# Two layers of feed-forward and mixed SSM, attention and spatial-gating blocks

A Trainium2 kernel in Tile, and a series of changes to it. Each change is traced through the code, then its result is given.

The kernel runs two layers over 256 tokens kept as two residual tiles `h[t]`; each layer is a feed-forward, a mixer with state-space, attention and spatial-gating branches, and a second feed-forward. Weights stream as [128, 1024] blocks through 4 `raw` slots, are split into F32R high and low parts in 10 `whi`/`wlo` slots, and each product is three matmuls accumulated in a PSUM `acc` tile. Evacuation and elementwise work are Python generators that `tick` steps once per matmul unit, or that `finish` drives to their end. Activations live in 19 `b4` slots and 6 `b2` slots, and transposes and small products pass through 2 `tr` slots of PSUM. Tile derives the waits on data from the reads and writes of tiles, and the order of the code fixes the order in which tiles of one tag take slots.

## The inputs

The reference program's inputs, by name, type and shape:

~~~text
x: float32 [1, 256, 1024]
ffn1_pre_g: float32 [2, 1024]
ffn1_w_gu: float32 [2, 1024, 5632]
ffn1_w_down: float32 [2, 2816, 1024]
ffn1_post_g: float32 [2, 1024]
mix_pre_g: float32 [2, 1024]
w_in: float32 [2, 1024, 10768]
conv_w: float32 [2, 4, 1536]
conv_b: float32 [2, 1536]
dt_bias: float32 [2, 16]
a_log: float32 [2, 16]
d_skip: float32 [2, 16]
ssm_norm_g: float32 [2, 1024]
sgu_ln_g: float32 [2, 1024]
sgu_ln_b: float32 [2, 1024]
sgu_w: float32 [2, 8, 128, 128]
sgu_b: float32 [2, 8, 128]
p_attn: float32 [2, 1024, 1024]
p_ssm: float32 [2, 1024, 1024]
p_sgu: float32 [2, 1024, 1024]
w_out: float32 [2, 1024, 1024]
mix_post_g: float32 [2, 1024]
ffn2_pre_g: float32 [2, 1024]
ffn2_w_gu: float32 [2, 1024, 5632]
ffn2_w_down: float32 [2, 2816, 1024]
ffn2_post_g: float32 [2, 1024]
~~~

## The kernel

This version passes the check below.

~~~python
from contextlib import ExitStack
import numpy as np
import concourse.bass as bass
import concourse.tile as tile
from concourse import mybir
from concourse._compat import with_exitstack
F32 = mybir.dt.float32
BF16 = mybir.dt.bfloat16
F32R = mybir.dt.float32r
AF = mybir.ActivationFunctionType
ALU = mybir.AluOpType
AX = mybir.AxisListType
P = 128
L = 2
S = 256
NT = S // P
D = 1024
KD = D // P
FF = 2816
KF = FF // P
NH = 8
HD = 128
SH = 16
SP = 64
SG = 2
CT = 12
EPS = 1e-6
NEG = -1e30
C_GELU = 0.7978845608028654
A_GELU = 0.044715
FCH = [512] * 5 + [256]
C_ID, C_TRI, C_MASK, C_D0, C_D1, C_N = 0, 128, 256, 384, 512, 768
G_F1, G_MX, G_F2, G_SSM, G_CW, G_CB, G_SB, G_N = 0, 8, 16, 24, 32, 80, 92, 100
RAW, SPLIT, HOLD, LEAD, NEAR = 4, 10, 6, 2, 3
B4, B2 = 19, 6
@with_exitstack
def trunk(ctx, tc, a):
    nc = tc.nc
    V, A, G, T = nc.vector, nc.scalar, nc.gpsimd, nc.tensor
    cst = ctx.enter_context(tc.tile_pool(name="cst", bufs=1))
    ring = ctx.enter_context(tc.tile_pool(name="ring", bufs=1))
    big = ctx.enter_context(tc.tile_pool(name="big", bufs=1))
    sm = ctx.enter_context(tc.tile_pool(name="sm", bufs=2))
    psum = ctx.enter_context(tc.tile_pool(name="psum", bufs=1, space=bass.MemoryType.PSUM))
    ctx.enter_context(tc.manual_schedule())
    def b4(name, shape=(P, 1024), dt=F32):
        return big.tile(list(shape), dt, name=name, tag="b4", bufs=B4)
    def b2(name, shape=(P, 512), dt=F32):
        return big.tile(list(shape), dt, name=name, tag="b2", bufs=B2)
    def acc(name):
        return psum.tile([P, 512], F32, name=name, tag="acc", bufs=6)
    def accs(name):
        slots = {}
        def dst(key, t):
            if (key, t) not in slots:
                slots[key, t] = acc(name)
            return slots[key, t]
        return slots, dst
    def tr(name):
        return psum.tile([P, 512], F32, name=name, tag="tr", bufs=2)
    def small(name, n, dt=F32, bufs=2):
        return sm.tile([P, n], dt, name=name, tag=name, bufs=bufs)
    con = cst.tile([P, C_N], F32, name="con")
    par = cst.tile([P, L, G_N], F32, name="par")
    h = [cst.tile([P, D], F32, name=f"h{t}") for t in range(NT)]
    nc.scalar.dma_start(con, a["con"])
    nc.scalar.dma_start(par, a["par"].rearrange("l p g -> p l g"))
    for t in range(NT):
        nc.sync.dma_start(h[t], a["x"][t * P:(t + 1) * P, :])
    ident, tri, mask = (con[:, o:o + P] for o in (C_ID, C_TRI, C_MASK))
    alibi = [con[:, C_D0:C_D1], con[:, C_D1:C_N]]
    hpar = cst.tile([P, L, 3, SH], F32, name="hpar")
    nc.gpsimd.dma_start(hpar, bass.AP(tensor=a["hpar"].tensor, offset=a["hpar"].offset,
                                      ap=[[0, P], [1, L * 3 * SH]]))
    ones = cst.tile([P, P], F32, name="ones")
    G.memset(ones, 1.0)
    nhalf = cst.tile([P, 1], F32, name="nhalf")
    G.memset(nhalf, -0.5)
    trir = cst.tile([P, P], F32R, name="trir")
    def row(name, l, width=D):
        t = b4(f"row_{name}{l}")
        src = a[name]
        nc.sync.dma_start(t[:, :width], bass.AP(tensor=src.tensor, offset=src.offset + l * width,
                                                  ap=[[0, P], [1, width]]))
        return t
    tasks = []
    def spawn(g, wait=0):
        e = [g, wait, False]
        tasks.append(e)
        return e
    def step(e):
        try:
            e[1] = next(e[0]) or 0
        except StopIteration:
            e[2] = True
            tasks.remove(e)
    def tick():
        for e in list(tasks):
            if e[2]:
                continue
            if e[1] > 0:
                e[1] -= 1
            else:
                step(e)
    def finish(*es):
        for e in es:
            while not e[2]:
                step(e)
    blocks = []
    for l in range(L):
        for n in range(44):
            blocks.append(a["gu1"][l, n])
        for n in range(KF):
            blocks.append(a["dn1"][l, n])
        for n in range(84 + 32):
            blocks.append(a["mix"][l, n])
        for n in range(44):
            blocks.append(a["gu2"][l, n])
        for n in range(KF):
            blocks.append(a["dn2"][l, n])
    NB = len(blocks)
    raws, parts = {}, {}
    todo = []
    def load(i):
        if i < NB:
            raws[i] = ring.tile([P, 1024], F32, name="raw", tag="raw", bufs=RAW)
            nc.sync.dma_start(raws[i], blocks[i])
    def split(i):
        if i >= NB:
            return
        hi = ring.tile([P, 1024], F32R, name="whi", tag="whi", bufs=SPLIT)
        lo = ring.tile([P, 1024], F32R, name="wlo", tag="wlo", bufs=SPLIT)
        w = raws.pop(i)
        A.copy(hi, w)
        V.tensor_tensor(lo, w, hi.bitcast(F32), op=ALU.subtract)
        parts[i] = (hi, lo)
        load(i + RAW)
    def done(i):
        del parts[i]
        todo.append(i + SPLIT)
    def need(i):
        while i not in parts:
            split(todo.pop(0))
    lead = [0]
    chains = [0]
    def pump():
        tick()
        if todo and (chains[0] == 0 or todo[0] - lead[0] <= NEAR):
            split(todo.pop(0))
    pos = [0]
    def unit(i, t, items, xh, xl, dst):
        hi, lo = parts[i]
        for k, off, n, key, first, last in items:
            o = dst(key, t)[:, :n]
            T.matmul(o, xh(k, t), hi[:, off:off + n], start=first, stop=False)
            T.matmul(o, xh(k, t), lo[:, off:off + n], start=False, stop=False)
            T.matmul(o, xl(k, t), hi[:, off:off + n], start=False, stop=last)
    def gemm(items, xh, xl, dst, head=0, tail=0, on_done=None):
        n = len(items)
        i0 = pos[0]
        pos[0] += n
        order = [(j, t, items[j]) for j in range(head, n - tail) for t in range(NT)]
        def by_tile(lo, hi):
            keys = sorted({it[3] for j in range(lo, hi) for it in items[j]})
            out = []
            for t in range(NT):
                if t == 0:
                    out += [(j, t, [it for it in items[j] if it[3] == key]) for key in keys for j in range(lo, hi)]
                else:
                    out += [(j, t, items[j]) for j in range(lo, hi)]
            return [p for p in out if p[2]]
        order = by_tile(0, head) + order + by_tile(n - tail, n)
        final = {j: n_ for n_, (j, _, _) in enumerate(order)}
        for n_, (j, t, part) in enumerate(order):
            need(i0 + j)
            lead[0] = max(lead[0], i0 + j)
            unit(i0 + j, t, part, xh, xl, dst)
            if final[j] == n_:
                done(i0 + j)
            if on_done is not None:
                for it in part:
                    if it[5]:
                        on_done(it[3], t)
            pump()
    def chunk(key, kt=KD, n=512):
        per = 1024 // n
        return [[(b * per + j, j * n, n, key, b * per + j == 0, b * per + j == kt - 1) for j in range(per)]
                for b in range(kt // per)]
    def rsqrt(ss, name, scale, eps=EPS, coef=1.0):
        ss = list(ss)
        v = small(name + "v", 1)
        G.tensor_scalar(v, ss[0], scale / coef ** 2, eps / coef ** 2, op0=ALU.mult, op1=ALU.add)
        if len(ss) > 1:
            G.tensor_scalar(v, ss[1], scale / coef ** 2, v, op0=ALU.mult, op1=ALU.add)
        r = small(name, 1, bufs=4)
        G.tensor_tensor(r, v, nhalf, op=ALU.pow)
        return r
    def sumsq(src, name):
        ss = small(name, 1, bufs=6)
        junk = b2("junk", (P, src.shape[-1]), BF16)
        A.activation(junk, src, AF.Square, accum_out=ss)
        return ss
    def to_parts(src, hi, lo, gcol=None, scale=None):
        for q in range(2):
            ps = tr("xtr")
            for j in range(4):
                k = q * 4 + j
                T.transpose(ps[:, j * P:(j + 1) * P], src[:, k * P:(k + 1) * P], ident)
            if gcol is None:
                o_h, o_l = (x[:, q * 4:q * 4 + 4, :] for x in (hi, lo))
                p3 = ps.rearrange("p (k t) -> p k t", k=4)
                if scale is None:
                    A.copy(o_h, p3)
                    V.tensor_tensor(o_l, p3, o_h.bitcast(F32), op=ALU.subtract)
                else:
                    A.activation(o_h, p3, AF.Copy, scale=scale)
                    V.scalar_tensor_tensor(o_l, p3, scale, o_h.bitcast(F32), op0=ALU.mult, op1=ALU.subtract)
            else:
                o_h, o_l = (x[:, q * 4:q * 4 + 4, :] for x in (hi, lo))
                xg = b2("xg", (P, 4, P))
                V.tensor_tensor(xg, ps.rearrange("p (k t) -> p k t", k=4),
                                gcol[:, q * 4:q * 4 + 4, None].to_broadcast([P, 4, P]), op=ALU.mult)
                A.copy(o_h, xg)
                V.tensor_tensor(o_l, xg, o_h.bitcast(F32), op=ALU.subtract)
            yield 0
    class XT:
        def __init__(self, name):
            self.hi, self.lo = {}, {}
            self.name = name
        def new(self, t):
            self.hi[t] = b4(f"{self.name}h{t}", (P, KD, P), F32R)
            self.lo[t] = b4(f"{self.name}l{t}", (P, KD, P), F32R)
            return self.hi[t], self.lo[t]
        def h(self, k, t):
            return self.hi[t][:, k, :]
        def l(self, k, t):
            return self.lo[t][:, k, :]
    def pre(t, x, r2, gcol):
        yield from to_parts(h[t], *x.new(t), gcol=gcol)
        yield 1
        r2[t] = rsqrt([sumsq(h[t], "s2")], "r2", 1.0 / D)
    class After:
        def __init__(self, slots, nxt):
            self.slots, self.nxt, self.ready, self.tasks = slots, nxt, set(), {}
        def __call__(self, key, t):
            self.ready.add((key, t))
            if t not in self.tasks:
                self.tasks[t] = spawn(self.run(t, *self.nxt))
        def run(self, t, grow, coef, x, r2, gcol, out):
            ss, pg = [], []
            for q in range(2):
                while (q, t) not in self.ready:
                    yield 0
                ss.append(sumsq(self.slots[q, t], "s1"))
                g = b2("pg")
                V.tensor_tensor(g, self.slots[q, t], grow[:, q * 512:q * 512 + 512], op=ALU.mult)
                pg.append(g)
                if q == 1:
                    chains[0] += 1
            r = rsqrt(ss, "r1", 1.0 / D, coef=coef)
            for q in range(2):
                c = slice(q * 512, q * 512 + 512)
                V.scalar_tensor_tensor(h[t][:, c], pg[q], r, h[t][:, c], op0=ALU.mult, op1=ALU.add)
                if out is not None:
                    nc.sync.dma_start(out[t * P:(t + 1) * P, c], h[t][:, c])
            if out is None:
                yield LEAD
                yield from to_parts(h[t], *x.new(t), gcol=gcol)
            chains[0] -= 1
            if out is None:
                yield 1
                r2[t] = rsqrt([sumsq(h[t], "s2")], "r2", 1.0 / D)
    def ffn(x, r2, nxt):
        hT = {}
        es = {}
        def evac(c, t, g, u, w):
            s = b2("silu")
            A.activation(s[:, :w], g[:, :w], AF.Silu, scale=r2[t])
            while u() is None:
                yield 0
            hh = b2("hh")
            V.scalar_tensor_tensor(hh[:, :w], u()[:, :w], r2[t], s[:, :w], op0=ALU.mult, op1=ALU.mult)
            yield 3
            n = w // P
            pt = tr("htr")
            for j in range(n):
                T.transpose(pt[:, j * P:(j + 1) * P], hh[:, j * P:(j + 1) * P], ident)
            if c not in hT:
                hT[c] = (b4("hTh", (P, NT, 4, P), F32R), b4("hTl", (P, NT, 4, P), F32R))
            hi, lo = (z[:, t, :n, :] for z in hT[c])
            p3 = pt[:, :w].rearrange("p (k t) -> p k t", k=n)
            A.copy(hi, p3)
            V.tensor_tensor(lo, p3, hi.bitcast(F32), op=ALU.subtract)
        def gated(c, w):
            slots, dst = accs("gu")
            full = {}
            def on_done(key, t):
                if key == 0:
                    es[c, t] = spawn(evac(c, t, slots[0, t], lambda: full.get(t), w))
                else:
                    full[t] = slots[1, t]
            gemm(chunk(0, n=w) + chunk(1, n=w), x.h, x.l, dst, head=HOLD if c == 0 else 0, on_done=on_done)
        for c, w in enumerate(FCH):
            gated(c, w)
        items = [[(k, 512 * j, 512, j, k == 0, k == KF - 1) for j in range(2)] for k in range(KF)]
        def hx(i):
            def get(k, t):
                finish(es[k // 4, t])
                return hT[k // 4][i][:, t, k % 4, :]
            return get
        slots, dst = accs("dn")
        after = After(slots, nxt)
        gemm(items, hx(0), hx(1), dst, tail=HOLD, on_done=after)
        return after.tasks
    def dt_weights(l):
        raw = small("dtraw", KD * SH, bufs=1)
        nc.sync.dma_start(raw, a["wdt"][l])
        yield 20
        hi, lo = small("dthi", KD * SH, F32R, 1), small("dtlo", KD * SH, F32R, 1)
        V.tensor_copy(hi, raw)
        V.tensor_tensor(lo, raw, hi.bitcast(F32), op=ALU.subtract)
        wdt[l] = hi, lo
    wdt = {}
    def spatial_weights(l):
        ws = b4("wsp", (P, 8, P))
        nc.sync.dma_start(ws, a["sgw"][l].rearrange("g j i -> j g i"))
        yield 10
        G.tensor_tensor(ws, ws, tri[:, None, :].to_broadcast([P, 8, P]), op=ALU.mult)
        wsp[l] = ws
    wsp = {}
    def mixer(l, x, r2, nxt):
        pl = par[:, l, :]
        def project(name, head=0, nch=1):
            slots, dst = accs(name)
            items = []
            for c in range(nch):
                items += chunk(c)
            gemm(items, x.h, x.l, dst, head=head)
            return [[slots[c, t] for t in range(NT)] for c in range(nch)]
        halfr, rq = {}, {}
        def factors():
            for t in range(NT):
                halfr[t] = small("halfr", 1, bufs=4)
                G.tensor_scalar(halfr[t], r2[t], 0.5, 0.0, op0=ALU.mult, op1=ALU.add)
                rq[t] = small("rq", 1, bufs=4)
                G.tensor_scalar(rq[t], r2[t], float(HD) ** -0.5, 0.0, op0=ALU.mult, op1=ALU.add)
        def tokens(ps, scales, name):
            out = []
            for t in range(NT):
                o = b2(name)
                A.activation(o, ps[t], AF.Copy, scale=scales[t])
                out.append(o)
            return out
        def transposed(toks, place, eng):
            for t in range(NT):
                ps = tr("ctr")
                for j in range(4):
                    T.transpose(ps[:, j * P:(j + 1) * P], toks[t][:, j * P:(j + 1) * P], ident)
                p3 = ps.rearrange("p (k t) -> p k t", k=4)
                if eng == "a":
                    A.copy(place(t), p3)
                else:
                    V.tensor_copy(place(t), p3)
                yield 0
        xs = {}
        bc = {}
        st = {}
        def conv(c, ps):
            toks = tokens(ps, r2, "xtok")
            xpad = b4("xpad", (P, 4, 260))
            G.memset(xpad[:, :, 0:3], 0.0)
            yield 2
            yield from transposed(toks, lambda t: xpad[:, :, 3 + t * P:3 + (t + 1) * P], "a")
            o = b4("conv", (P, 4, S))
            w = lambda j, k: pl[:, G_CW + 4 * (4 * c + j) + k:G_CW + 4 * (4 * c + j) + k + 1]
            for j in range(4):
                ct = 4 * c + j
                A.activation(o[:, j, :], xpad[:, j, 3:3 + S], AF.Identity, scale=w(j, 3),
                             bias=pl[:, G_CB + ct:G_CB + ct + 1])
            for jj in (0, 2):
                for k in range(3):
                    for j in (jj, jj + 1):
                        V.scalar_tensor_tensor(o[:, j, :], xpad[:, j, k:k + S], w(j, k), o[:, j, :],
                                               op0=ALU.mult, op1=ALU.add)
                yield 1
            oT = b4("convs", (P, 4, S))
            A.activation(oT, o, AF.Silu)
            yield 5
            if c < 2:
                for t in range(NT):
                    if t not in xs:
                        xs[t] = b4(f"xs{t}")
                    pt = tr("xstr")
                    for j in range(4):
                        T.transpose(pt[:, j * P:(j + 1) * P], oT[:, j, t * P:(t + 1) * P], ident)
                    A.copy(xs[t][:, 512 * c:512 * c + 512], pt)
                    yield 0
            else:
                bc["T"] = oT
                pt = tr("btr")
                for g in range(SG):
                    T.transpose(pt[:, g * P:(g + 1) * P], oT[:, g, 0:P], ident)
                bc["b"] = b2("btok", (P, SG * P))
                A.copy(bc["b"], pt[:, :SG * P])
        def dt_task(wdt):
            hi, lo = wdt
            ps = tr("dtps")
            for t in range(NT):
                o = ps[:, t * SH:(t + 1) * SH]
                for k in range(KD):
                    c = slice(k * SH, (k + 1) * SH)
                    T.matmul(o, x.h(k, t), hi[:, c], start=k == 0, stop=False)
                    T.matmul(o, x.h(k, t), lo[:, c], start=False, stop=False)
                    T.matmul(o, x.l(k, t), hi[:, c], start=False, stop=k == KD - 1)
            n = NT * SH
            v = small("dtv", n)
            for t in range(NT):
                V.scalar_tensor_tensor(v[:, t * SH:(t + 1) * SH], ps[:, t * SH:(t + 1) * SH], r2[t],
                                       hpar[:, l, 0, :], op0=ALU.mult, op1=ALU.add)
            av = small("dtav", n)
            V.scalar_tensor_tensor(av, v, -1.0, v, op0=ALU.mult, op1=ALU.max)
            e = small("dte", n)
            A.activation(e, av, AF.Exp, scale=-1.0)
            den = small("dtden", n)
            V.tensor_scalar(den, e, 2.0, None, op0=ALU.add)
            V.reciprocal(den, den)
            z = small("dtz", n)
            V.tensor_tensor(z, e, den, op=ALU.mult)
            z2 = small("dtz2", n)
            V.tensor_tensor(z2, z, z, op=ALU.mult)
            p = small("dtp", n)
            V.tensor_scalar(p, z2, 1.0 / 17, None, op0=ALU.mult)
            yield 0
            for m in (15, 13, 11, 9, 7, 5, 3):
                V.scalar_tensor_tensor(p, p, 1.0 / m, z2, op0=ALU.add, op1=ALU.mult)
            V.scalar_tensor_tensor(p, p, 1.0, z, op0=ALU.add, op1=ALU.mult)
            V.tensor_scalar(v, v, 0.0, None, op0=ALU.max)
            dt = small("dt", n)
            V.scalar_tensor_tensor(dt, p, 2.0, v, op0=ALU.mult, op1=ALU.add)
            ea = small("ea", SH)
            A.activation(ea, hpar[:, l, 1, :], AF.Exp)
            dta = small("dta", n)
            d3 = lambda q: q.rearrange("p (t h) -> p t h", t=NT)
            V.scalar_tensor_tensor(d3(dta), d3(dt), -1.0, ea[:, None, :].to_broadcast([P, NT, SH]),
                                   op0=ALU.mult, op1=ALU.mult)
            dh, dl = small("dtah", n, F32R), small("dtal", n, F32R)
            V.tensor_copy(dh, dta)
            V.tensor_tensor(dl, dta, dh.bitcast(F32), op=ALU.subtract)
            yield 3
            pa = tr("acs")
            T.matmul(pa[:, 0:n], tri, dta, start=True, stop=True)
            T.matmul(pa[:, n:n + SH], ones, dta[:, 0:SH], start=True, stop=True)
            nacs = small("nacs", n)
            V.tensor_scalar(nacs, pa[:, 0:n], -1.0, None, op0=ALU.mult)
            eac = small("eac", SH)
            A.activation(eac, pa[:, SH:n], AF.Exp)
            dec = small("dec", SH)
            V.tensor_tensor(dec, pa[:, n:n + SH], nacs[:, 0:SH], op=ALU.add)
            A.activation(dec, dec, AF.Exp)
            V.tensor_tensor(dec, dec, dt[:, 0:SH], op=ALU.mult)
            st.update(dt=dt, dh=dh, dl=dl, nacs=nacs, eac=eac, dec=dec)
        zs = {}
        def z_evac(c, ps):
            for t in range(NT):
                if t not in zs:
                    zs[t] = b4(f"zs{t}")
                A.activation(zs[t][:, 512 * c:512 * c + 512], ps[t], AF.Silu,
                             scale=r2[t])
            yield 0
        h3 = lambda q, n=SH: q.rearrange("p (h e) -> p h e", h=n)
        def ssd(ysx, rs):
            bT = lambda g, t: bc["T"][:, g, t * P:(t + 1) * P]
            cT = lambda g, t: bc["T"][:, 2 + g, t * P:(t + 1) * P]
            xdt = {}
            for t in range(NT):
                xdt[t] = b4(f"xdt{t}")
                G.tensor_tensor(h3(xdt[t]), h3(xs[t]),
                                st["dt"][:, t * SH:(t + 1) * SH, None].to_broadcast([P, SH, SP]), op=ALU.mult)
            xw = b4("xw")
            G.tensor_tensor(h3(xw), h3(xs[0]), st["dec"][:, :, None].to_broadcast([P, SH, SP]), op=ALU.mult)
            pc = tr("cb")
            for t in range(NT):
                for g in range(SG):
                    T.matmul(pc[:, (2 * t + g) * P:(2 * t + g + 1) * P], bT(g, t), cT(g, t), start=True, stop=True)
            cb = b2("cbt")
            A.copy(cb, pc)
            yield 1
            y = {}
            for t in range(NT):
                y[t] = b4(f"y{t}")
                G.tensor_tensor(h3(y[t]), h3(xs[t]), hpar[:, l, 2, :, None].to_broadcast([P, SH, SP]),
                                op=ALU.mult)
            ws = {}
            def weights(t, q):
                pb = tr("seg")
                for j in range(4):
                    c = t * SH + q * 4 + j
                    o = pb[:, j * P:(j + 1) * P]
                    T.matmul(o, st["dh"][:, c:c + 1].to_broadcast([P, P]), trir, start=True, stop=False)
                    T.matmul(o, st["dl"][:, c:c + 1].to_broadcast([P, P]), trir, start=False, stop=True)
                w = b2("ssw", (P, 4, P))
                V.tensor_tensor(w, pb.rearrange("p (h i) -> p h i", h=4),
                                mask[:, None, :].to_broadcast([P, 4, P]), op=ALU.add)
                for j in range(4):
                    c = t * SH + q * 4 + j
                    A.activation(w[:, j, :], w[:, j, :], AF.Exp, bias=st["nacs"][:, c:c + 1])
                cc = 2 * t + q // 2
                V.tensor_tensor(w, w, cb[:, None, cc * P:(cc + 1) * P].to_broadcast([P, 4, P]), op=ALU.mult)
                ws[t, q] = w
            state = b4("state")
            for t in range(NT):
                for g in range(SG):
                    weights(t, 2 * g)
                    yield 1
                    weights(t, 2 * g + 1)
                    if t == 0:
                        pst = tr("state")
                        T.matmul(pst, bc["b"][:, g * P:(g + 1) * P], xw[:, 512 * g:512 * g + 512],
                                 start=True, stop=True)
                        A.copy(state[:, 512 * g:512 * g + 512], pst)
                    yield 3
                    c = slice(512 * g, 512 * g + 512)
                    py = tr("yd")
                    for q in (2 * g, 2 * g + 1):
                        for j in range(4):
                            hh = q * 4 + j
                            T.matmul(py[:, (hh - 8 * g) * SP:(hh - 8 * g + 1) * SP], ws[t, q][:, j, :],
                                     xdt[t][:, hh * SP:(hh + 1) * SP], start=True, stop=True)
                        ws.pop((t, q))
                    V.tensor_tensor(y[t][:, c], py, y[t][:, c], op=ALU.add)
                    if t == 1:
                        po = tr("yo")
                        T.matmul(po, cT(g, 1), state[:, c], start=True, stop=True)
                        tmp = b2("yo")
                        V.tensor_tensor(h3(tmp, 8), h3(po, 8),
                                        st["eac"][:, 8 * g:8 * g + 8, None].to_broadcast([P, 8, SP]), op=ALU.mult)
                        V.tensor_tensor(y[t][:, c], y[t][:, c], tmp, op=ALU.add)
                    V.tensor_tensor(y[t][:, c], y[t][:, c], zs[t][:, c], op=ALU.mult)
                rs[t] = rsqrt([sumsq(y[t], "sy")], "rs", 1.0 / D, coef=0.5)
                yield 3
                yield from to_parts(y[t], *ysx.new(t), gcol=pl[:, G_SSM:G_SSM + 8])
        qk = {}
        def qk_evac(which, c, ps):
            toks = tokens(ps, rq if which == "q" else r2, "qtok")
            o = b4(f"{which}T", (P, 4, S))
            qk[which, c] = o
            yield 2
            yield from transposed(toks, lambda t: o[:, :, t * P:(t + 1) * P], "v")
        vv = {}
        def v_evac(c, ps):
            for t in range(NT):
                if t not in vv:
                    vv[t] = b4(f"v{t}")
                A.activation(vv[t][:, 512 * c:512 * c + 512], ps[t], AF.Copy, scale=r2[t])
            yield 0
        def attention(yax):
            for t in range(NT):
                n = (t + 1) * P
                per = 512 // n
                sc = {}
                mx = small("mx", NH)
                for g in range(2):
                    sc[g] = b4("sc", (P, 4, n))
                    for u in range(0, 4, per):
                        ps = tr("qk")
                        for j in range(per):
                            hh = u + j
                            T.matmul(ps[:, j * n:(j + 1) * n], qk["q", g][:, hh, t * P:(t + 1) * P],
                                     qk["k", g][:, hh, 0:n], start=True, stop=True)
                        for j in range(per):
                            hh = u + j
                            V.scalar_tensor_tensor(sc[g][:, hh, :], alibi[t], 2.0 ** -(4 * g + hh + 1),
                                                   ps[:, j * n:(j + 1) * n], op0=ALU.mult, op1=ALU.add)
                        yield 0
                    V.reduce_max(mx[:, 4 * g:4 * g + 4], sc[g], axis=AX.X)
                nmx = small("nmx", NH)
                V.tensor_scalar(nmx, mx, -1.0, None, op0=ALU.mult)
                den = small("den", NH)
                for g in range(2):
                    for j in range(4):
                        c = slice(4 * g + j, 4 * g + j + 1)
                        A.activation(sc[g][:, j, :], sc[g][:, j, :], AF.Exp, bias=nmx[:, c], accum_out=den[:, c])
                    yield 0
                rden = small("rden", NH)
                V.reciprocal(rden, den)
                ya = b4("ya")
                for g in range(2):
                    yield 1
                    pts = {}
                    for k in range(t + 1):
                        pt = tr("ptr")
                        for j in range(4):
                            T.transpose(pt[:, j * P:(j + 1) * P], sc[g][:, j, k * P:(k + 1) * P], ident)
                        pts[k] = b2("pT", (P, 4, P))
                        A.copy(pts[k], pt.rearrange("p (h q) -> p h q", h=4))
                        yield 0
                    yield 1
                    po = tr("pv")
                    for j in range(4):
                        hh = 4 * g + j
                        for k in range(t + 1):
                            T.matmul(po[:, j * P:(j + 1) * P], pts[k][:, j, :], vv[k][:, hh * HD:(hh + 1) * HD],
                                     start=k == 0, stop=k == t)
                    V.tensor_tensor(h3(ya[:, 512 * g:512 * g + 512], 4), h3(po, 4),
                                    rden[:, 4 * g:4 * g + 4, None].to_broadcast([P, 4, HD]), op=ALU.mult)
                yield 2
                yield from to_parts(ya, *yax.new(t))
        uu, vg = {}, {}
        def gelu_evac(store, name, c, ps):
            for t in range(NT):
                if t not in store:
                    store[t] = b4(f"{name}{t}")
                p1 = ps[t]
                xx = b2("gx")
                A.activation(xx, p1, AF.Copy, scale=r2[t])
                x2 = b2("gx2")
                A.activation(x2, p1, AF.Square, scale=r2[t])
                V.scalar_tensor_tensor(x2, x2, 1.0 / A_GELU, xx, op0=ALU.add, op1=ALU.mult)
                A.activation(x2, x2, AF.Tanh, scale=C_GELU * A_GELU)
                V.scalar_tensor_tensor(store[t][:, 512 * c:512 * c + 512], x2, 1.0, xx, op0=ALU.add, op1=ALU.mult)
                yield 0
        def sgu(ycx):
            lng, lnb = row("sgu_ln_g", l), row("sgu_ln_b", l)
            ws = wsp[l]
            for t in range(NT):
                bs = small("bs", 12)
                for q in range(2):
                    V.bn_stats(bs[:, 6 * q:6 * q + 6], vg[t][:, 512 * q:512 * q + 512])
                mv = small("mv", 2)
                V.bn_aggr(mv, bs)
                rv = rsqrt([mv[:, 1:2]], "rv", 1.0, eps=4 * EPS)
                V.scalar_tensor_tensor(vg[t], vg[t], mv[:, 0:1], lng, op0=ALU.subtract, op1=ALU.mult)
                V.scalar_tensor_tensor(vg[t], vg[t], rv, lnb, op0=ALU.mult, op1=ALU.add)
                yield 3
                for q in range(2):
                    ps = tr("sv")
                    for j in range(4):
                        g = 4 * q + j
                        T.matmul(ps[:, j * P:(j + 1) * P], ws[:, g, :], vg[t][:, g * P:(g + 1) * P],
                                 start=True, stop=True)
                    for j in range(4):
                        g = 4 * q + j
                        o = uu[t][:, g * P:(g + 1) * P]
                        V.scalar_tensor_tensor(o, ps[:, j * P:(j + 1) * P], pl[:, G_SB + g:G_SB + g + 1], o,
                                               op0=ALU.add, op1=ALU.mult)
                    yield 0
                yield 2
                yield from to_parts(uu[t], *ycx.new(t), scale=0.5)
        merged = {}
        def gate_evac(store, c, ps, rs):
            for t in range(NT):
                g = b2("gate")
                A.activation(g, ps[t], AF.Tanh, scale=halfr[t])
                V.tensor_scalar(g, g, 1.0, 0.5 if rs is None else rs[t], op0=ALU.add, op1=ALU.mult)
                store[c, t] = g
            yield 0
        def merge(t, slots, ready, store, first, then=None):
            if first:
                merged[t] = b4(f"merged{t}")
            for c in range(2):
                while (c, t) not in ready:
                    yield 0
                o = merged[t][:, 512 * c:512 * c + 512]
                p1 = slots[c, t]
                if first:
                    V.tensor_tensor(o, p1, store[c, t], op=ALU.mult)
                else:
                    g = store[c, t]
                    V.tensor_tensor(g, p1, g, op=ALU.mult)
                    V.tensor_tensor(o, o, g, op=ALU.add)
            yield 0
            if then is not None:
                yield 2
                yield from to_parts(merged[t], *then.new(t))
        def branch(bx, rs, need, first=False, then=None):
            store = {}
            es = []
            for c in range(2):
                [ps] = project("gate")
                es.append(spawn(gate_evac(store, c, ps, rs)))
            finish(*need)
            finish(*es)
            slots, dst = accs("br")
            ready, out = set(), {}
            def on_done(key, t):
                ready.add((key, t))
                if t not in out:
                    out[t] = spawn(merge(t, slots, ready, store, first, then))
            gemm(chunk(0) + chunk(1), bx.h, bx.l, dst, tail=8 if then is not None else 0, on_done=on_done)
            return out
        ysx, yax, ycx, mx = XT("ys"), XT("ya"), XT("yc"), XT("mg")
        rs = {}
        cv = []
        for c, ps in enumerate(project("xbc", head=HOLD, nch=2)):
            cv.append(spawn(conv(c, ps)))
        factors()
        cv.append(spawn(conv(2, project("xbc")[0])))
        ze = [spawn(z_evac(c, project("z")[0])) for c in range(2)]
        finish(*cv)
        dte = spawn(dt_task(wdt[l]))
        at = [spawn(qk_evac("q", 0, project("q")[0]))]
        finish(dte, *ze)
        ss = spawn(ssd(ysx, rs))
        at.append(spawn(qk_evac("q", 1, project("q")[0])))
        for c in range(2):
            at.append(spawn(qk_evac("k", c, project("k")[0])))
        for c in range(2):
            at.append(spawn(v_evac(c, project("v")[0])))
        finish(ss)
        finish(*at)
        att = spawn(attention(yax))
        b0 = branch(ysx, rs, [ss], first=True)
        gl = []
        for c in range(2):
            gl.append(spawn(gelu_evac(vg, "vg", c, project("vg")[0])))
        for c in range(2):
            gl.append(spawn(gelu_evac(uu, "u", c, project("u")[0])))
        gw = spawn(spatial_weights(l))
        finish(*gl)
        finish(gw)
        sg = spawn(sgu(ycx))
        b1 = branch(yax, None, [att, *b0.values()])
        b2_ = branch(ycx, None, [sg, *b1.values()], then=mx)
        ready = set()
        def mh(k, t):
            if t not in ready:
                finish(b2_[t])
                ready.add(t)
            return mx.h(k, t)
        slots, dst = accs("wo")
        after = After(slots, nxt)
        gemm(chunk(0) + chunk(1), mh, mx.l, dst, head=8, on_done=after)
        return after.tasks
    for i in range(RAW):
        load(i)
    x, r2 = XT("x"), {}
    first = [spawn(pre(t, x, r2, par[:, 0, G_F1:G_F1 + 8])) for t in range(NT)]
    for _ in range(2):
        step(first[0])
    for i in range(3):
        split(i)
    for _ in range(2):
        step(first[1])
    for i in range(3, SPLIT):
        split(i)
    finish(*first)
    V.tensor_copy(trir, tri)
    for l in range(L):
        def stage(name, coef, gpre, l=l):
            nx, nr = XT("x"), {}
            return nx, nr, (row(name, l), coef, nx, nr, gpre, a["out"] if gpre is None else None)
        nx, nr, nxt = stage("ffn1_post_g", 0.5, par[:, l, G_MX:G_MX + 8])
        dtw = spawn(dt_weights(l))
        tail = ffn(x, r2, nxt)
        finish(dtw)
        x, r2 = guarded(nx, gate_on(tail, finish)), nr
        nx, nr, nxt = stage("mix_post_g", 1.0, par[:, l, G_F2:G_F2 + 8])
        tail = mixer(l, x, r2, nxt)
        x, r2 = guarded(nx, gate_on(tail, finish)), nr
        last = l == L - 1
        nx, nr, nxt = stage("ffn2_post_g", 0.5, None if last else par[:, l + 1, G_F1:G_F1 + 8])
        tail = ffn(x, r2, nxt)
        if last:
            finish(*tail.values())
        else:
            x, r2 = guarded(nx, gate_on(tail, finish)), nr
def gate_on(tail, finish):
    seen = set()
    def wait(t):
        if t not in seen:
            finish(tail[t])
            seen.add(t)
    return wait
class guarded:
    def __init__(self, x, wait):
        self.x, self.wait = x, wait
    def h(self, k, t):
        self.wait(t)
        return self.x.h(k, t)
    def l(self, k, t):
        return self.x.l(k, t)
def _chunks(w, n=512):
    lay, k, cols = w.shape
    per = 1024 // n
    v = w.reshape(lay, k // (per * P), per, P, cols // n, n).transpose(0, 4, 1, 3, 2, 5)
    return v.reshape(lay, cols // n, k // (per * P), P, 1024)
def _gated(w):
    parts = []
    c0 = 0
    for n in FCH:
        for half in (0, FF):
            parts.append(_chunks(w[:, :, half + c0:half + c0 + n], n)[:, 0])
        c0 += n
    return np.ascontiguousarray(np.concatenate(parts, axis=1))
def _constants():
    i = np.arange(P)
    con = np.zeros((P, C_N), np.float32)
    con[:, C_ID:C_ID + P] = np.eye(P)
    con[:, C_TRI:C_TRI + P] = i[:, None] <= i[None, :]
    con[:, C_MASK:C_MASK + P] = np.where(i[:, None] <= i[None, :], 0.0, NEG)
    for o, t in ((C_D0, 0), (C_D1, 1)):
        q, k = t * P + i[:, None], np.arange((t + 1) * P)[None, :]
        con[:, o:o + (t + 1) * P] = np.where(k <= q, k - q, NEG)
    return con
def _arrays(i):
    f = {k: np.ascontiguousarray(v, dtype=np.float32) for k, v in i.items()}
    w = f["w_in"]
    cut = np.cumsum([0, 1024, 1024, 1024, 1024, 1536, 16, 1024, 1024, 1024, 1024, 1024])
    q, k, v, z, xbc, dt, u, vg, g0, g1, g2 = (w[:, :, s:e] for s, e in zip(cut[:-1], cut[1:]))
    order = [xbc, z, q, k, v, g1, f["p_ssm"], vg, u, g0, f["p_attn"], g2, f["p_sgu"], f["w_out"]]
    mix = [_chunks(m).reshape(L, -1, P, 1024) for m in order]
    col = lambda m: m.reshape(L, -1, P).transpose(0, 2, 1)
    par = np.concatenate(
        [col(f["ffn1_pre_g"]), col(f["mix_pre_g"]), col(f["ffn2_pre_g"]), col(f["ssm_norm_g"]),
         f["conv_w"].reshape(L, 4, CT, P).transpose(0, 3, 2, 1).reshape(L, P, 48),
         col(f["conv_b"]), f["sgu_b"].transpose(0, 2, 1)], axis=2)
    return {
        "x": f["x"].reshape(S, D),
        "con": _constants(),
        "par": par,
        "hpar": np.stack([f["dt_bias"], f["a_log"], f["d_skip"]], axis=1),
        "gu1": _gated(f["ffn1_w_gu"]),
        "dn1": f["ffn1_w_down"].reshape(L, KF, P, D),
        "gu2": _gated(f["ffn2_w_gu"]),
        "dn2": f["ffn2_w_down"].reshape(L, KF, P, D),
        "mix": np.concatenate(mix, axis=1),
        "wdt": dt.reshape(L, KD, P, SH).transpose(0, 2, 1, 3).reshape(L, P, KD * SH),
        "sgw": f["sgu_w"].transpose(0, 1, 3, 2),
        "ffn1_post_g": f["ffn1_post_g"],
        "mix_post_g": f["mix_post_g"],
        "ffn2_post_g": f["ffn2_post_g"],
        "sgu_ln_g": f["sgu_ln_g"],
        "sgu_ln_b": f["sgu_ln_b"],
    }
def kernel(**inputs):
    import concourse.bacc as _bacc
    from concourse.bass_utils import run_bass_kernel_spmd as _run
    nc = _bacc.Bacc("TRN2", target_bir_lowering=False, num_devices=1)
    arrays, a = {}, {}
    for name, v in _arrays(inputs).items():
        v = np.ascontiguousarray(v)
        arrays[f"in_{name}"] = v
        a[name] = nc.dram_tensor(f"in_{name}", v.shape, mybir.dt.from_np(v.dtype), kind="ExternalInput").ap()
    a["out"] = nc.dram_tensor("out_0", (S, D), F32, kind="ExternalOutput").ap()
    with tile.TileContext(nc) as tc:
        trunk(tc, a)
    r = _run(nc, [arrays], core_ids=[0])
    return r.results[0]["out_0"].reshape(1, S, D)
~~~

## The check

Each version is built for the chip and then run in the instruction-level simulator with its race detector on. The run must end, and the outputs must be finite and agree with the reference within bounds. A version can fail by a data race (a PSUM bank conflict among them), a semaphore race, a deadlock, NaN or inf, wrong values, a read of memory that it has not written, or a refusal by the build. The simulator fills memory that was never written with NaN and refuses most reads of bytes that still belong to an earlier tile. Tile gives a tile its slot at its first write; tiles of one tag take their slots in the order in which the code first writes them, while other ready work may be reordered; a deadlock over slots is found when the kernel is built.

## Change 1, to the kernel above

~~~diff
--- before.py
+++ after.py
@@ -255,8 +255,6 @@
                 g = b2("pg")
                 V.tensor_tensor(g, self.slots[q, t], grow[:, q * 512:q * 512 + 512], op=ALU.mult)
                 pg.append(g)
-                if q == 1:
-                    chains[0] += 1
             r = rsqrt(ss, "r1", 1.0 / D, coef=coef)
             for q in range(2):
                 c = slice(q * 512, q * 512 + 512)
@@ -265,11 +263,7 @@
                     nc.sync.dma_start(out[t * P:(t + 1) * P, c], h[t][:, c])
             if out is None:
                 yield LEAD
-                yield from to_parts(h[t], *x.new(t), gcol=gcol)
-            chains[0] -= 1
-            if out is None:
-                yield 1
-                r2[t] = rsqrt([sumsq(h[t], "s2")], "r2", 1.0 / D)
+                yield from pre(t, x, r2, gcol)
     def ffn(x, r2, nxt):
         hT = {}
         es = {}
~~~

The change removes both updates of `chains[0]` from `After.run`, so `pump` may split a block on every call, and hands the closing `to_parts` and `rsqrt` steps to `pre`. Two things are to be checked: whether each `whi`/`wlo` slot that `split` now fills earlier is released by matmuls already issued, and whether `pre` writes the next stage's `x` parts and `r2[t]` before any reader.

`done(i)` runs when `final[j] == n_`, which is after the last `unit` of block i, and appends `i + SPLIT`. `pump` follows in the same iteration. With `chains[0]` fixed at 0 it pops that entry at once, so `todo` never holds more than one. `split(i + 10)` then writes the eleventh `whi`/`wlo` pair counted from block i, into the slot that block i held, and all matmuls on block i stand earlier in the code. The parts that those matmuls read were split ten blocks before, so no such wait points at later work.

`pre(t, x, r2, gcol)` receives `nx` and `nr`: it runs `to_parts` on `h[t]`, `yield 1`, then sets `r2[t]`. Both halves of `h[t]` are written by the loop over `q` before `yield LEAD`. A reader reaches the parts through `guarded.h` or `guarded.l`, which call `finish(tail[t])` and so run `pre` to its end. `evac` and `factors` read `r2[t]` only after a `unit` has made that call for the same tile. In the last stage `out` is set, `pre` is skipped, and nothing reads `nr`.

Verdict: it passes the check.

Result: the version passed the check.

## Change 2, on top of change 1

~~~diff
--- before.py
+++ after.py
@@ -31,7 +31,7 @@
 FCH = [512] * 5 + [256]
 C_ID, C_TRI, C_MASK, C_D0, C_D1, C_N = 0, 128, 256, 384, 512, 768
 G_F1, G_MX, G_F2, G_SSM, G_CW, G_CB, G_SB, G_N = 0, 8, 16, 24, 32, 80, 92, 100
-RAW, SPLIT, HOLD, LEAD, NEAR = 4, 10, 6, 2, 3
+RAW, SPLIT, HOLD, LEAD = 4, 10, 6, 2
 B4, B2 = 19, 6
 @with_exitstack
 def trunk(ctx, tc, a):
@@ -80,7 +80,7 @@
     def row(name, l, width=D):
         t = b4(f"row_{name}{l}")
         src = a[name]
-        nc.sync.dma_start(t[:, :width], bass.AP(tensor=src.tensor, offset=src.offset + l * width,
+        nc.gpsimd.dma_start(t[:, :width], bass.AP(tensor=src.tensor, offset=src.offset + l * width,
                                                   ap=[[0, P], [1, width]]))
         return t
     tasks = []
@@ -138,14 +138,9 @@
     def done(i):
         del parts[i]
         todo.append(i + SPLIT)
-    def need(i):
-        while i not in parts:
-            split(todo.pop(0))
-    lead = [0]
-    chains = [0]
     def pump():
         tick()
-        if todo and (chains[0] == 0 or todo[0] - lead[0] <= NEAR):
+        while todo:
             split(todo.pop(0))
     pos = [0]
     def unit(i, t, items, xh, xl, dst):
@@ -172,8 +167,6 @@
         order = by_tile(0, head) + order + by_tile(n - tail, n)
         final = {j: n_ for n_, (j, _, _) in enumerate(order)}
         for n_, (j, t, part) in enumerate(order):
-            need(i0 + j)
-            lead[0] = max(lead[0], i0 + j)
             unit(i0 + j, t, part, xh, xl, dst)
             if final[j] == n_:
                 done(i0 + j)
@@ -274,7 +267,7 @@
                 yield 0
             hh = b2("hh")
             V.scalar_tensor_tensor(hh[:, :w], u()[:, :w], r2[t], s[:, :w], op0=ALU.mult, op1=ALU.mult)
-            yield 3
+            yield 2
             n = w // P
             pt = tr("htr")
             for j in range(n):
@@ -396,6 +389,13 @@
                     T.transpose(pt[:, g * P:(g + 1) * P], oT[:, g, 0:P], ident)
                 bc["b"] = b2("btok", (P, SG * P))
                 A.copy(bc["b"], pt[:, :SG * P])
+        def dt_project():
+            raw = small("dtraw", KD * SH, bufs=1)
+            nc.gpsimd.dma_start(raw, a["wdt"][l])
+            hi, lo = small("dthi", KD * SH, F32R, 1), small("dtlo", KD * SH, F32R, 1)
+            V.tensor_copy(hi, raw)
+            V.tensor_tensor(lo, raw, hi.bitcast(F32), op=ALU.subtract)
+            return hi, lo
         def dt_task(wdt):
             hi, lo = wdt
             ps = tr("dtps")
@@ -615,7 +615,9 @@
                 yield 0
         def sgu(ycx):
             lng, lnb = row("sgu_ln_g", l), row("sgu_ln_b", l)
-            ws = wsp[l]
+            ws = b4("wsp", (P, 8, P))
+            nc.gpsimd.dma_start(ws, a["sgw"][l].rearrange("g j i -> j g i"))
+            G.tensor_tensor(ws, ws, tri[:, None, :].to_broadcast([P, 8, P]), op=ALU.mult)
             for t in range(NT):
                 bs = small("bs", 12)
                 for q in range(2):
@@ -682,6 +684,7 @@
                     out[t] = spawn(merge(t, slots, ready, store, first, then))
             gemm(chunk(0) + chunk(1), bx.h, bx.l, dst, tail=8 if then is not None else 0, on_done=on_done)
             return out
+        wdt = dt_project()
         ysx, yax, ycx, mx = XT("ys"), XT("ya"), XT("yc"), XT("mg")
         rs = {}
         cv = []
@@ -691,7 +694,7 @@
         cv.append(spawn(conv(2, project("xbc")[0])))
         ze = [spawn(z_evac(c, project("z")[0])) for c in range(2)]
         finish(*cv)
-        dte = spawn(dt_task(wdt[l]))
+        dte = spawn(dt_task(wdt))
         at = [spawn(qk_evac("q", 0, project("q")[0]))]
         finish(dte, *ze)
         ss = spawn(ssd(ysx, rs))
@@ -703,15 +706,12 @@
         finish(ss)
         finish(*at)
         att = spawn(attention(yax))
-        b0 = branch(ysx, rs, [ss], first=True)
         gl = []
         for c in range(2):
             gl.append(spawn(gelu_evac(vg, "vg", c, project("vg")[0])))
         for c in range(2):
             gl.append(spawn(gelu_evac(uu, "u", c, project("u")[0])))
-        gw = spawn(spatial_weights(l))
-        finish(*gl)
-        finish(gw)
+        b0 = branch(ysx, rs, [ss, *gl], first=True)
         sg = spawn(sgu(ycx))
         b1 = branch(yax, None, [att, *b0.values()])
         b2_ = branch(ycx, None, [sg, *b1.values()], then=mx)
@@ -744,9 +744,7 @@
             nx, nr = XT("x"), {}
             return nx, nr, (row(name, l), coef, nx, nr, gpre, a["out"] if gpre is None else None)
         nx, nr, nxt = stage("ffn1_post_g", 0.5, par[:, l, G_MX:G_MX + 8])
-        dtw = spawn(dt_weights(l))
         tail = ffn(x, r2, nxt)
-        finish(dtw)
         x, r2 = guarded(nx, gate_on(tail, finish)), nr
         nx, nr, nxt = stage("mix_post_g", 1.0, par[:, l, G_F2:G_F2 + 8])
         tail = mixer(l, x, r2, nxt)
@@ -801,7 +799,7 @@
     w = f["w_in"]
     cut = np.cumsum([0, 1024, 1024, 1024, 1024, 1536, 16, 1024, 1024, 1024, 1024, 1024])
     q, k, v, z, xbc, dt, u, vg, g0, g1, g2 = (w[:, :, s:e] for s, e in zip(cut[:-1], cut[1:]))
-    order = [xbc, z, q, k, v, g1, f["p_ssm"], vg, u, g0, f["p_attn"], g2, f["p_sgu"], f["w_out"]]
+    order = [xbc, z, q, k, v, vg, u, g1, f["p_ssm"], g0, f["p_attn"], g2, f["p_sgu"], f["w_out"]]
     mix = [_chunks(m).reshape(L, -1, P, 1024) for m in order]
     col = lambda m: m.reshape(L, -1, P).transpose(0, 2, 1)
     par = np.concatenate(
~~~

The change drops `need` and the `chains` gate, moves row, dt and spatial weight loads to gpsimd queues inside their users, and runs the `vg` and `u` projections before the first `branch`. Two things are to be checked: whether the `mix` blocks arrive in the order in which `project` and `branch` consume them, and whether the 19 `b4` slots cover `vg`, `u`, `ysx` and attention's tiles together.

In `order` the blocks are now `xbc` 0–11, `z` to `v` 12–43, `vg` 44–51, `u` 52–59, `g1` 60–67, `p_ssm` 68–75. `mixer` calls `project` for `xbc`, `z`, `q`, `k`, `v`, then twice for `vg` and twice for `u`; `branch` then takes two gate chunks and eight blocks. `pos[0]` deals blocks in that order. `while todo` splits block i + 10 right after `done(i)`, and the `head` and `tail` windows span at most 8 blocks, so no `unit` meets a missing part.

With `vg0` and `vg1` written, `b4` holds x 4, row 1, `qT` 2, `kT` 2, `v` 2, `ysx` 4, `vg` 2: 17. `ya` and `yah0` make 19; `yal0` waits for `ya`, whose last transposes use the other `tr` slot and need no later vector work. Tile 1's first `sc` waits for `qT` and `kT` of group 0, freed by the next score matmuls in the other `tr` slot. Group 1's pair makes room for `u0` and `u1`. At `p_ssm` the count is x 4, row 1, `ysx` 4, `yax` 4, `vg` 2, `u` 2, `merged` 2: 19. `wsp` is written after `ysx` is read.

Verdict: it passes the check.

Result: the version passed the check.

## Change 3, to the kernel above

~~~diff
--- before.py
+++ after.py
@@ -807,7 +807,7 @@
     w = f["w_in"]
     cut = np.cumsum([0, 1024, 1024, 1024, 1024, 1536, 16, 1024, 1024, 1024, 1024, 1024])
     q, k, v, z, xbc, dt, u, vg, g0, g1, g2 = (w[:, :, s:e] for s, e in zip(cut[:-1], cut[1:]))
-    order = [xbc, z, q, k, v, g1, f["p_ssm"], vg, u, g0, f["p_attn"], g2, f["p_sgu"], f["w_out"]]
+    order = [xbc, z, q, k, v, vg, u, g1, f["p_ssm"], g0, f["p_attn"], g2, f["p_sgu"], f["w_out"]]
     mix = [_chunks(m).reshape(L, -1, P, 1024) for m in order]
     col = lambda m: m.reshape(L, -1, P).transpose(0, 2, 1)
     par = np.concatenate(
~~~

The change moves `vg` and `u` ahead of `g1` and `p_ssm` in the host's `order` list for the `mix` array and leaves the device code as it is. Two things are to be checked: whether each layer's `mix` array still holds the 116 blocks that `blocks` indexes, and whether the sequence of `project` and `branch` calls in `mixer` consumes them in that order.

`_chunks` turns each 1024 by 1024 matrix into 8 blocks and `xbc` into 12. The reordered list has the same 14 members, so each layer has 12 + 13 × 8 = 116 blocks, equal to `84 + 32`. Every shape holds and the build has nothing to refuse.

`gemm` takes blocks by `pos[0]` alone; the name given to `project` only labels PSUM tiles. `xbc`, `z`, `q`, `k` and `v` use blocks 0–43 on both sides. The code then calls `branch(ysx, rs, [ss], first=True)`: two `project("gate")` calls take 44–51 and its eight-block `gemm` takes 52–59. The array now holds `vg` and `u` there. `project("vg")` takes 60–67, now `g1`, and `project("u")` takes 68–75, now `p_ssm`. From block 76 the list and the calls agree again.

So `gate_evac` applies its tanh to x times the `vg` columns, `ysx` is multiplied by the `u` columns, and `gelu_evac` receives products with `g1` and `p_ssm`. This happens in both layers. All results are finite and of the right shape, and the output is wrong.

Verdict: it gives wrong values.

Result: the version gave wrong values.

~~~text
output 0 (1, 256, 1024): relative error 1.104e+00 (under 2e-2 is asked for); farthest at (0, 137, 26): 4.552345275878906 for -4.8617024421691895
~~~

## Change 4, to the kernel above

~~~diff
--- before.py
+++ after.py
@@ -709,14 +709,13 @@
         finish(ss)
         finish(*at)
         att = spawn(attention(yax))
-        b0 = branch(ysx, rs, [ss], first=True)
+        gw = spawn(spatial_weights(l))
         gl = []
         for c in range(2):
             gl.append(spawn(gelu_evac(vg, "vg", c, project("vg")[0])))
         for c in range(2):
             gl.append(spawn(gelu_evac(uu, "u", c, project("u")[0])))
-        gw = spawn(spatial_weights(l))
-        finish(*gl)
+        b0 = branch(ysx, rs, [ss, *gl], first=True)
         finish(gw)
         sg = spawn(sgu(ycx))
         b1 = branch(yax, None, [att, *b0.values()])
~~~

The change spawns `spatial_weights` and runs the `vg` and `u` projections before the first `branch`, which now finishes the `gelu_evac` tasks as well. Two things are to be checked: whether the 19 `b4` slots hold `wsp`, `vg` and `u` beside `ysx` and attention's tiles, and whether the order of blocks in `mix` matches the new order of `gemm` calls.

`attention` starts with 15 `b4` slots held: x 4, `row_mix_post_g` 1, `qT` 2, `kT` 2, `v` 2, `ysx` 4. The first step of `spatial_weights` writes `wsp`, 16; `gelu_evac` writes `vg0` and `vg1`, 18; tile 0's `ya` makes 19. In `to_parts(ya, *yax.new(t))`, `yah0` takes the slot of `ya` once the second four transposes have read it. `yal0` needs a twentieth.

The subtract that first writes `yal0` reads one `xtr`, and the next subtract reads the other, so both `tr` slots stay held. Tile 1's score matmul needs a `tr` slot for `qk`, and only attention past that point releases `qT`, `kT` and `v`. The last readers of x, `ysx`, `vg`, `wsp` and the row stand behind it. The subtract of `split` waits on the vector queue, which `tc.manual_schedule()` keeps in the order of the code, so four `raw` tiles stay held and the next load waits. The circle is closed.

`order` still lists `g1` and `p_ssm` before `vg`, so `project("vg")` takes `g1` blocks; the build stops before values exist.

Verdict: it deadlocks.

Result: the version deadlocked.

~~~text
DeadlockException: Deadlock detected!
Tile raw_3382 (needed by I-3383, InstDMACopy from kernel.py::127) is waiting for a slot of tag 'raw' (without tag= or offset=, a tile's tag is its name) of pool 'ring' (bufs=4); all of that tag's slots are held by raw_3271, raw_3297, raw_3315, raw_3339.
Tile yal0_3363 (needed by I-3370, InstTensorTensor from kernel.py::214) is waiting for a slot of tag 'b4' of pool 'big' (bufs=19); all of that tag's slots are held by kT_2717, kT_2860, qT_2418, qT_2589, row_mix_post_g0_1646, v0_3018, v1_3020, vg0_3238, vg1_3259, wsp_3129, xh0_1585, xh1_1674, xl0_1586, xl1_1675, yah0_3362, ysh0_2737, ysh1_3059, ysl0_2738, ysl1_3060.
Tile qk_3405 (needed by I-3406, InstMatmult from kernel.py::568) is waiting for a slot of tag 'tr' of pool 'psum' (bufs=2); all of that tag's slots are held by xtr_3364, xtr_3390.
[cut]
~~~

## Change 5, to the kernel above

~~~diff
--- before.py
+++ after.py
@@ -372,20 +372,18 @@
             yield 2
             yield from transposed(toks, lambda t: xpad[:, :, 3 + t * P:3 + (t + 1) * P], "a")
             o = b4("conv", (P, 4, S))
-            w = lambda j, k: pl[:, G_CW + 4 * (4 * c + j) + k:G_CW + 4 * (4 * c + j) + k + 1]
             for j in range(4):
                 ct = 4 * c + j
-                A.activation(o[:, j, :], xpad[:, j, 3:3 + S], AF.Identity, scale=w(j, 3),
-                             bias=pl[:, G_CB + ct:G_CB + ct + 1])
-            for jj in (0, 2):
+                w = lambda k: pl[:, G_CW + 4 * ct + k:G_CW + 4 * ct + k + 1]
+                V.tensor_scalar(o[:, j, :], xpad[:, j, 3:3 + S], w(3), pl[:, G_CB + ct:G_CB + ct + 1],
+                                op0=ALU.mult, op1=ALU.add)
                 for k in range(3):
-                    for j in (jj, jj + 1):
-                        V.scalar_tensor_tensor(o[:, j, :], xpad[:, j, k:k + S], w(j, k), o[:, j, :],
-                                               op0=ALU.mult, op1=ALU.add)
-                yield 1
+                    V.scalar_tensor_tensor(o[:, j, :], xpad[:, j, k:k + S], w(k), o[:, j, :],
+                                           op0=ALU.mult, op1=ALU.add)
+                yield 0
             oT = b4("convs", (P, 4, S))
             A.activation(oT, o, AF.Silu)
-            yield 5
+            yield 2
             if c < 2:
                 for t in range(NT):
                     if t not in xs:
@@ -402,6 +400,13 @@
                     T.transpose(pt[:, g * P:(g + 1) * P], oT[:, g, 0:P], ident)
                 bc["b"] = b2("btok", (P, SG * P))
                 A.copy(bc["b"], pt[:, :SG * P])
+        def dt_project():
+            raw = small("dtraw", KD * SH, bufs=1)
+            nc.gpsimd.dma_start(raw, a["wdt"][l])
+            hi, lo = small("dthi", KD * SH, F32R, 1), small("dtlo", KD * SH, F32R, 1)
+            V.tensor_copy(hi, raw)
+            V.tensor_tensor(lo, raw, hi.bitcast(F32), op=ALU.subtract)
+            return hi, lo
         def dt_task(wdt):
             hi, lo = wdt
             ps = tr("dtps")
~~~

The change computes the convolution's first tap with `V.tensor_scalar` instead of an activation, handles one `j` per step, shortens the wait after `oT`, and adds an uncalled `dt_project`. Two things are to be checked: whether `w(k)` and the `G_CB` column select channel tile `ct`'s per-partition scalars at each use, and whether the new yields keep `xpad`, `conv`, `convs` and `tr` slots releasable in write order.

`w` is rebound in each pass to a lambda over the current `ct = 4 * c + j` and is called before that pass yields, so it reads column `G_CW + 4 * ct + k`. The host lays `conv_w` out by channel tile, then tap, over 48 columns: ct 11 and k 3 give column 79, just below `G_CB` = 80. The bias columns run from 80 to 91. `V.tensor_scalar` takes both as `[P, 1]` fp32 operands; the Trainium skill's page on DVE scalar operands requires two such scalars to share a dtype, and they do. The first tap with its bias is written before the three in-place taps.

Each `ctr`, `xstr` and `btr` tile of `conv` is read by `A.copy` in the step that fills it, so no `tr` slot is held across a yield. `xpad` is last read by the taps and `conv` by the Silu, both emitted before `convs` is used. Three convolutions of three tiles, x 4, row 1, `xs` 2 and `zs` 2 make 18 of 19 `b4` slots. `dt_project` emits nothing, since no line calls it.

Verdict: it passes the check.

Result: the version passed the check.
